# A change to a kernel

A Trainium2 kernel in Tile. Each change is traced through the code before it is run; then its result is given, and at the end why.

## The inputs

From the reference program:

~~~python
D_MODEL = 1024
BATCH = 1
SEQ = 1024
DEPTH = 2
N_MIXERS = 2
CONV_EXPAND = 2
CONV_WIDTH = D_MODEL * CONV_EXPAND
CONV_K = 3
HEAD_DIM = 64
HEADS_PER_GROUP = D_MODEL // HEAD_DIM
DILATED_GROUPS = ((128, 1), (512, 4), (2048, 16))
N_GROUPS = len(DILATED_GROUPS)
ATTN_WIDTH = HEADS_PER_GROUP * HEAD_DIM
QKV_COLS = N_GROUPS * 3 * ATTN_WIDTH
BLOCK = 128
N_BUCKETS = 32
MAX_DISTANCE = 2048
EPS = 1e-6
N_CONV_LAYERS = (DEPTH + 1) // 2
N_ATTN_LAYERS = DEPTH // 2
kernel_name = "hybrid_shortconv_dilated_attn_trunk"
_drawn_inputs = setup_inputs
def setup_inputs(seed: int = 0) -> dict:
    key = jax.random.key(seed)
    ks = jax.random.split(key, 12)
    f32 = jnp.float32
    nc, na = N_CONV_LAYERS, N_ATTN_LAYERS
    x = jax.random.normal(ks[0], (BATCH, SEQ, D_MODEL), f32)
    conv_norm = 1.0 + 0.1 * jax.random.normal(ks[1], (nc, D_MODEL), f32)
    conv_w_in = jax.random.normal(ks[2], (nc, D_MODEL, 4 * CONV_WIDTH), f32) * D_MODEL ** -0.5
    conv_w = jax.random.normal(ks[3], (nc, CONV_K, CONV_WIDTH), f32) * CONV_K ** -0.5
    conv_w_out = jax.random.normal(ks[4], (nc, CONV_WIDTH, D_MODEL), f32) * CONV_WIDTH ** -0.5
    attn_norm = 1.0 + 0.1 * jax.random.normal(ks[5], (na, D_MODEL), f32)
    attn_w_in = jax.random.normal(ks[6], (na, D_MODEL, QKV_COLS + ATTN_WIDTH), f32) * D_MODEL ** -0.5
    attn_q_gain = 1.0 + 0.1 * jax.random.normal(ks[7], (na, N_GROUPS, HEAD_DIM), f32)
    attn_k_gain = 1.0 + 0.1 * jax.random.normal(ks[8], (na, N_GROUPS, HEAD_DIM), f32)
    attn_w_out = jax.random.normal(ks[9], (na, ATTN_WIDTH, D_MODEL), f32) * ATTN_WIDTH ** -0.5
    rel_bias = 0.5 * jax.random.normal(ks[10], (N_BUCKETS, N_GROUPS * HEADS_PER_GROUP), f32)
    return {"x": x, "conv_norm": conv_norm, "conv_w_in": conv_w_in, "conv_w": conv_w,
            "conv_w_out": conv_w_out, "attn_norm": attn_norm, "attn_w_in": attn_w_in,
            "attn_q_gain": attn_q_gain, "attn_k_gain": attn_k_gain, "attn_w_out": attn_w_out,
            "rel_bias": rel_bias}
def setup_inputs(seed=0):
    import zlib
    import numpy as np
    out = dict(_drawn_inputs(seed))
    spreads = {}
    factors = {'attn_norm': 4.017, 'attn_q_gain': 8.0, 'attn_k_gain': 8.0}
    for name, (base, spread) in spreads.items():
        noise = np.random.default_rng([zlib.crc32(name.encode()), seed]).standard_normal(out[name].shape)
        drawn = base * np.exp(spread * noise) if base else spread * noise
        out[name] = __import__('jax').numpy.asarray(drawn.astype(out[name].dtype))
    for name, factor in factors.items():
        out[name] = (out[name] * factor).astype(out[name].dtype)
    return out
~~~

## The kernel

This version passes the check below. Parts that the changes do not touch are left out, as marked.

~~~python
import math
from contextlib import ExitStack
import numpy as np
import concourse.bass as bass
import concourse.tile as tile
from concourse import mybir
from concourse._compat import with_exitstack
F32 = mybir.dt.float32
F32R = mybir.dt.float32r
I32 = mybir.dt.int32
AF = mybir.ActivationFunctionType
OP = mybir.AluOpType
AX = mybir.AxisListType
PSUM = bass.MemoryType.PSUM
DRAM = bass.MemoryType.DRAM
P = 128
D = 1024
S = 1024
KT = D // P
HALF = 512
# ... lines 21 to 24 left out
HP = H // 2
G = 3
# ... lines 27 to 29 left out
def trunk(ctx: ExitStack, tc: tile.TileContext, a, out):
    nc = tc.nc
    consts = ctx.enter_context(tc.tile_pool(name="consts", bufs=1))
    dram = ctx.enter_context(tc.tile_pool(name="dram", bufs=1, space=DRAM))
# ... lines 34 to 36 left out
    def const(name, shape):
        t = consts.tile(shape, F32, name=name)
        later.append((t, name))
# ... lines 40 to 43 left out
    def raw_row(src):
        raw = wp.tile([P, 1024], F32, name="wraw", tag="wraw", bufs=2)
        nc.sync.dma_start(raw, src)
        return raw
    def rsqrt(pool, src, n, name, y=None):
        if y is None:
# ... lines 50 to 59 left out
    ident = const("ident", [P, P])
# ... lines 61 to 63 left out
    gain = const("gain", [P, G, 2])
# ... lines 65 to 72 left out
    sqacc = consts.tile([P, S], F32, name="sqacc")
# ... lines 74 to 76 left out
    def stats(hf, pool, tmp):
        h4 = slice(4 * hf, 4 * hf + 4)
        ps = pool.tile([P, HALF], F32, name="st", tag="st")
        mean_square(tmp, sqacc, ps, 4, lambda t, j: t[:, hf * HALF + j * P:hf * HALF + (j + 1) * P])
        nc.vector.tensor_scalar(ms2[:, h4], ps[:, :4], 1.0 / D, EPS, op0=OP.mult, op1=OP.add)
        rsqrt(tmp, ms2[:, h4], 4, "rt", rtok[:, h4])
    def spread(hf, src, pool):
        cs = slice(hf * HALF, hf * HALF + HALF)
        pb = pool.tile([P, HALF], F32, name="st", tag="st")
        for j in range(4):
            b = hf * 4 + j
            nc.tensor.transpose(pb[:, j * P:(j + 1) * P], src[:, b:b + 1].to_broadcast([P, P]), ident)
        if src is rtok:
            nc.scalar.activation(R1[:, cs], pb, AF.Copy)
        else:
            mt = ftile()
            mc = mt.rearrange("p (c q) -> p c q", q=32)
            nc.vector.transpose(mc, pb.rearrange("p (c q) -> p c q", q=32))
            nc.vector.tensor_scalar(er2[:, hf * 16:(hf + 1) * 16], mc[:, :, 0], 8.0 * EPS, None, op0=OP.mult)
    R1 = sqacc
    x1d = dram.tile([KT, P, S], F32, name="x1d")
    vecd = dram.tile([G, H, 512], F32, name="vecd")
    sk0 = dram.tile([H, P * 385], F32, name="sk0")
    sk1 = dram.tile([H, P * 385], F32, name="sk1")
    sk2 = dram.tile([H, P * 257], F32, name="sk2")
    qkd = dram.tile([HP, G, 2, P, S], F32, name="qkd")
    vd = dram.tile([HP, G, 2, P, HALF], F32, name="vd")
    zd = dram.tile([HP, P, S], F32, name="zd")
    nld = dram.tile([HP, S, 2, 4], F32, name="nld")
    fd = dram.tile([HP, G, 2, S], F32, name="fd")
    ydc = dram.tile([2, NE, P, HALF], F32, name="ydc")
    def half(hf):
        return slice(hf * HALF, hf * HALF + HALF)
    def blk(t, g, b):
        if g == 0:
# ... lines 112 to 118 stand in the diff
            tc.tile_pool(name="pp", bufs=3, space=PSUM) as pp, tc.tile_pool(name="cps", bufs=4, space=PSUM) as cps, tc.tile_pool(name="cst", bufs=1, space=PSUM) as cst:
        R2 = sqacc
        B, X = {}, {}
        def block(slot):
            pool = sle if slot in "ef" else sl
            return pool.tile([P, 4, 2, HALF], F32R, name="blk" + slot, tag="blk" + slot)
        def ftile():
            t = fp.tile([P, HALF], F32, name="f", tag="f", bufs=12)
            return t
        def gtile():
            t = cp.tile([P, HALF], F32, name="g", tag="g", bufs=3)
            return t
        def raw_w(src, parts=1):
            t = wq.tile([P, 1024], F32, name="wr", tag="wr", bufs=2)
            for c in range(parts):
                cs = slice(c * 1024 // parts, (c + 1) * 1024 // parts)
                nc.sync.dma_start(t[:, cs], src[:, cs])
            return t
        def split_w(src):
            t = wq.tile([P, 2, HALF], F32R, name="ws", tag="ws", bufs=8)
            nc.scalar.activation(t[:, 0], src, AF.Copy)
            nc.vector.tensor_tensor(t[:, 1], src, t[:, 0].bitcast(F32), op=OP.subtract)
            return t
        def load_x(hf):
            for kt in range(KT):
                xt = X[hf, kt] = ftile()
                if kt % 4 == 0:
                    B[kt // 4, hf] = block("abfg"[2 * hf + kt // 4])
                nc.sync.dma_start(xt, a["x"][hf, kt])
                if hf == kt == 0:
                    r0 = raw_w(a["conv_w_in"][0, 0], 2)
                hi, lo = (B[kt // 4, hf][:, kt % 4, i] for i in range(2))
                nc.scalar.activation(hi, xt, AF.Copy, scale=g1[:, kt:kt + 1])
                nc.vector.scalar_tensor_tensor(lo, xt, g1[:, kt:kt + 1], hi.bitcast(F32), op0=OP.mult,
# ... lines 153 to 155 left out
                if hf == 0 and kt == 1:
                    W[0].append(split_w(r0[:, HALF:]))
                if hf == 1:
                    square(0, kt)
        def square(hf, kt):
            cs = slice(hf * HALF, hf * HALF + HALF)
            xt = X[hf, kt]
            if kt == 0:
                nc.scalar.activation(sqacc[:, cs], xt, AF.Square)
            else:
                nc.scalar.activation(xt, xt, AF.Square)
                nc.vector.tensor_tensor(sqacc[:, cs], sqacc[:, cs], xt, op=OP.add)
        def mixed(T):
# ... lines 169 to 178 left out
            for i in range(4):
# ... lines 180 to 188 left out
                fourth.append(a21)
# ... lines 190 to 194 left out
        def row_stats(hf):
            cs = slice(hf * HALF, hf * HALF + HALF)
# ... lines 197 to 201 left out
        def row_spread(hf):
            cs = slice(hf * HALF, hf * HALF + HALF)
            rt = rts[hf]
            pb = cst.tile([P, HALF], F32, name="st", tag="st")
            for j in range(4):
                nc.tensor.transpose(pb[:, j * P:(j + 1) * P], rt[:, j:j + 1].to_broadcast([P, P]), ident)
            nc.scalar.activation(R[:, cs], pb, AF.Copy)
            nc.scalar.activation(R2[:, cs], R[:, cs], AF.Square)
# ... lines 210 to 222 left out
        def skew(v, h0):
            sk, w = ((sk0, 384), (sk1, 384), (sk2, 256))[v]
            tc.keep_in_program_order(
                nc.gpsimd.dma_start(sk[h0:h0 + 4].rearrange("h (i m) -> i h m", m=w + 1)[:, :, :w],
                                    vecd[v, h0:h0 + 4][None, :, :w].to_broadcast([P, 4, w])))
        def prepare(s1_, s2_):
            w = {}
            r1, r2 = raw_w(s1_, 2), raw_w(s2_, 2)
            lo_, up_ = slice(0, HALF), slice(HALF, 1024)
# ... lines 232 to 253 left out
        def product(ps, w, b, new, end):
            for k in range(4):
                ws = slice(k * P, k * P + P)
# ... lines 257 to 268 left out
        def strassen(sources, pair, between, made):
# ... lines 270 to 272 left out
            for n in range(len(sources)):
                now = pair(n, w[n])
                nxt = prepare(*sources[n + 1]) if n + 1 < len(sources) else iter(())
                for at, (name, who) in enumerate(((1, now), (2, now), (4, last), (6, now), (5, now), (3, last), (7, now))):
                    if who is not None:
# ... lines 278 to 280 left out
                    if got is not None and len(w) == n + 1:
                        w.append(got)
# ... lines 283 to 285 left out
        with tc.tile_pool(name="rp", bufs=1, side="right") as rp, tc.tile_pool(name="cp", bufs=2, side="right") as cp, \
                tc.manual_schedule(engines={mybir.EngineType.PE}):
            R = rp.tile([P, S], F32, name="R")
            rel = cp.tile([33, G * H], F32, name="rel", tag="rel", bufs=1)
            VB, US, TS, SZ = {}, {}, {}, {}
            def vb_of(e):
                if e not in VB:
                    VB[e] = cp.tile([P, 2 + S], F32, name="vb", tag="vb")
                    nc.gpsimd.memset(VB[e][:, 0:2], 0.0)
                return VB[e]
            def gate_z(e, hf, z):
                nc.scalar.activation(z, z, AF.Silu)
                nc.gpsimd.tensor_tensor(z, z, R[:, half(hf)], op=OP.mult)
                SZ[e, hf] = z
            def taps(e, hf):
                t = gtile()
                o, vb = hf * HALF, VB[e]
                nc.scalar.activation(t, vb[:, o:o + HALF], AF.Copy, scale=cw[:, e, 0:1])
                nc.vector.scalar_tensor_tensor(t, vb[:, o + 1:o + 1 + HALF], cw[:, e, 1:2], t, op0=OP.mult, op1=OP.add)
                nc.vector.scalar_tensor_tensor(t, vb[:, o + 2:o + 2 + HALF], cw[:, e, 2:3], t, op0=OP.mult, op1=OP.add)
# ... lines 306 to 312 left out
            def products(k, hf, pool=cps):
                ps = pool.tile([P, HALF], F32, name="pp", tag="pp")
                for kt in range(KT):
                    w, b = W[k][kt // 4], B[kt // 4, hf]
                    ws = slice(kt % 4 * P, kt % 4 * P + P)
# ... lines 318 to 321 left out
            def evac(e, k, hf, ps):
                cs = half(hf)
                if k == 0:
                    US[e, hf] = ftile()
                    nc.vector.tensor_tensor(US[e, hf], ps, R2[:, cs], op=OP.mult)
                elif k == 1:
                    nc.vector.tensor_tensor(vb_of(e)[:, 2 + hf * HALF:2 + hf * HALF + HALF], ps, US[e, hf], op=OP.mult)
                elif k == 2:
                    z = ftile()
                    nc.vector.tensor_tensor(z, ps, R[:, cs], op=OP.mult)
# ... lines 332 to 374 left out
            def pair(n, w):
# ... lines 376 to 381 left out
                def p2():
# ... lines 383 to 385 left out
                    if pr == 0:
                        nc.gpsimd.tensor_tensor(c11, c11, R2[:, half(0)], op=OP.mult)
                        US[e, 0] = c11
                    else:
                        nc.gpsimd.tensor_tensor(c11, c11, R[:, half(0)], op=OP.mult)
# ... lines 391 to 407 left out
                def p3():
                    product(v["z"], w[3], B[1, 1], False, True)
                    c12 = added(v["z"], v["u2"])
                    if pr == 0:
                        nc.gpsimd.tensor_tensor(c12, c12, R2[:, half(1)], op=OP.mult)
                        nc.vector.tensor_tensor(vb_of(e)[:, 2 + HALF:2 + S], v["c22"], c12, op=OP.mult)
                        taps(e, 1)
                    else:
                        nc.gpsimd.tensor_tensor(c12, c12, R[:, half(1)], op=OP.mult)
# ... lines 417 to 432 left out
        with tc.tile_pool(name="ev", bufs=1, side="right", reuse_waits="tile") as ev, tc.tile_pool(name="xb", bufs=1, side="right", reuse_waits="tile") as xb, \
                tc.tile_pool(name="sm", bufs=2, side="right", reuse_waits="tile") as sm, \
# ... lines 435 to 438 left out
            def parts_of(dst, i, src, scale=None):
                hi, lo = dst[:, i, 0], dst[:, i, 1]
                if scale is None:
                    nc.scalar.activation(hi, src, AF.Copy)
                    nc.vector.tensor_tensor(lo, src, hi.bitcast(F32), op=OP.subtract)
                else:
                    nc.scalar.activation(hi, src, AF.Copy, scale=scale)
                    nc.vector.scalar_tensor_tensor(lo, src, scale, hi.bitcast(F32), op0=OP.mult, op1=OP.subtract)
# ... lines 447 to 455 left out
            def x1_tile(hf, kt):
                t = ftile()
                nc.sync.dma_start(t, x1d[kt, :, half(hf)])
# ... lines 459 to 461 left out
            def chunk(hf, dt, q):
# ... lines 463 to 465 left out
                for k in range(4):
                    ws = slice(k * P, k * P + P)
# ... lines 468 to 470 left out
            def row(hf, dt):
                cs = half(hf)
# ... lines 473 to 476 left out
                nc.gpsimd.dma_start(x1d[dt, :, cs], x1)
# ... lines 478 to 497 left out
                if dt == 0:
                    nc.scalar.activation(sqacc[:, cs], x1, AF.Square)
                else:
                    sq = ftile()
                    nc.scalar.activation(sq, x1, AF.Square)
                    nc.gpsimd.tensor_tensor(sqacc[:, cs], sqacc[:, cs], sq, op=OP.add)
# ... lines 504 to 516 left out
            for hf in range(2):
                for dt in order[:2]:
                    WO[dt, 1] = out_w(dt, 1)
                for q in range(4):
                    for dt in order[:2]:
                        chunk(hf, dt, q)
                for n, dt in enumerate(order):
                    if n > 1:
                        for c in range(2):
                            WO[dt, c] = out_w(dt, c)
                        if hf == 0 and n == KT - 1:
                            next_half(0)
                        for q in range(4):
                            chunk(hf, dt, q)
                            if hf == 0 and n == KT - 1 and q < 3:
                                next_half(q + 1)
                    row(hf, dt)
                    if hf == 1 and n == 2:
                        stats(0, cst, sm)
                    elif hf == 1 and n == 3:
                        spread(0, rtok, cst)
                    elif hf == 1 and n == 4:
                        spread(0, ms2, cst)
            units = [(hp, g) for hp in range(HP) for g in range(G)]
            pairs = []
            for m in range(12):
                pairs += [("qk",) + units[2 * m], ("qk",) + units[2 * m + 1]]
                pairs += [("z", 2 * (m // 3 - 1))] if m in (3, 6) else []
                pairs += [("v", 2 * m)]
            pairs += [("z", 4), ("z", 6)]
            def sources(p):
                if p[0] == "qk":
                    return [a["wqk"][p[1], p[2], i] for i in range(2)]
                if p[0] == "v":
# ... lines 551 to 565 stand in the diff
                kind = p[0]
                v, u = {}, {}
                def got(col, hf, t, ps=None):
                    cs = half(hf)
                    if kind == "qk":
                        if ps is not None:
                            t = copied(ps)
                        u[col, hf] = t
                        if "st" not in u:
                            u["st"] = sm.tile([P, 2, 32], F32, name="st", tag="st")
                        sq = ftile()
                        nc.scalar.activation(sq, t, AF.Square)
                        nc.vector.tensor_reduce(out=u["st"][:, col, hf * 16:(hf + 1) * 16],
                                                in_=sq.rearrange("p (c q) -> p c q", q=32), op=OP.add, axis=AX.X,
# ... lines 580 to 589 stand in the diff
                            nc.vector.tensor_tensor(t, ps, R1[:, cs], op=OP.mult)
                        else:
                            nc.gpsimd.tensor_tensor(t, t, R1[:, cs], op=OP.mult)
                        nc.scalar.activation(t, t, AF.Silu)
                        nc.gpsimd.dma_start(zd[p[1] + col, :, cs], t)
                def norm():
                    pst = cst.tile([P, HALF], F32, name="st", tag="st")
                    nc.tensor.matmul(pst[:, :64], swap, u["st"].rearrange("p w c -> p (w c)"), start=True, stop=True)
                    ag = sm.tile([P, 2, 32], F32, name="ag", tag="ag", bufs=1)
                    nc.vector.scalar_tensor_tensor(ag, pst[:, :64].rearrange("p (w c) -> p w c", w=2), 8.0 / 64,
# ... lines 600 to 607 stand in the diff
                            rb = ftile()
# ... lines 609 to 622 stand in the diff
                    if q:
                        pv = cps.tile([P, 4, P], F32, name="pp", tag="pp")
                    else:
                        pv = cst.tile([P, 4, P], F32, name="st", tag="st")
                    for i in range(4):
                        nc.tensor.transpose(pv[:, i], blk(vt, g, 4 * q + i), ident)
                    o = ftile()
                    if q:
                        nc.vector.tensor_copy(o, pv.rearrange("p a b -> p (a b)"))
                    else:
                        nc.scalar.activation(o, pv.rearrange("p a b -> p (a b)"), AF.Copy)
                    nc.gpsimd.dma_start(vd[hp, g, q], o)
                if kind == "qk":
                    due[n + 2, 0] = [norm]
                elif kind == "v":
                    for i in range(4):
                        due[n + 2, i + 1] = [lambda i=i: turn(i // 2, i % 2)]
                def p1():
                    v["x"] = pp.tile([P, HALF], F32, name="pp", tag="pp")
                    product(v["x"], w[1], B[0, 0], True, True)
                    v["m1"] = copied(v["x"])
                def p2():
                    z = cps.tile([P, HALF], F32, name="pp", tag="pp")
                    product(z, w[2], B[1, 0], True, True)
                    got(0, 0, added(z, v["m1"]))
                def p6():
                    product(v["x"], w[6], T[2], False, True)
                    v["u2"] = copied(v["x"])
                def p5():
                    v["z"] = cps.tile([P, HALF], F32, name="pp", tag="pp")
                    product(v["z"], w[5], T[1], True, True)
                def p7():
                    product(v["x"], w[7], T[3], False, True)
                    got(1, 1, added(v["z"], copied(v["x"])))
# ... lines 657 to 696 left out
    wp = ctx.enter_context(tc.tile_pool(name="wp", bufs=4, reuse_waits="tile"))
    with tc.tile_pool(name="sp", bufs=1, space=PSUM) as sp, tc.tile_pool(name="ptp", bufs=2, space=PSUM) as ptp, \
# ... lines 699 to 701 left out
            tc.tile_pool(name="sm", bufs=2, reuse_waits="tile") as sm, \
            tc.manual_schedule(engines={getattr(mybir.EngineType, e)
                                        for e in ("PE", "DVE", "Activation", "Pool", "SP")}):
        def parts_tile():
            t = ap.tile([P, 2, S], F32R, name="y2", tag="y2", bufs=7)
            return t
        QK, VS, SZ, y2, part = {}, {}, {}, {}, {}
        acc = [ap.tile([P, S], F32, name="acc", tag=f"acc{dt}", bufs=1) for dt in range(KT)]
        def loads(hp, g):
            QK[hp, g] = [ap.tile([P, S], F32, name="qk", tag="qk", bufs=6) for _ in range(2)]
            for i in range(2):
                nc.sync.dma_start(QK[hp, g][i], qkd[hp, g, i])
            if g == 2:
                SZ[hp] = ap.tile([P, S], F32, name="sz", tag="sz", bufs=2)
                nc.sync.dma_start(SZ[hp], zd[hp])
        def load_v(hp, g):
            VS[hp, g] = ap.tile([P, 8, P], F32, name="V", tag="V", bufs=3)
            for q in range(2):
                nc.sync.dma_start(VS[hp, g][:, 4 * q:4 * q + 4].rearrange("p a b -> p (a b)"), vd[hp, g, q])
        banks = [sp.tile([P, 4, P], F32, name="ps", tag=f"ps{i}") for i in range(3)]
        for t in banks:
            nc.vector.memset(t, 0.0)
        turns = [0]
        def scores():
            turns[0] += 1
            return banks[turns[0] % 3]
        O = {}
        flip = [0]
        def copy(dst, src, s):
            flip[0] += 1
            if s == 0 and flip[0] % 4 == 1:
                nc.vector.tensor_copy(dst, src)
            else:
                nc.scalar.activation(dst, src, AF.Copy)
        def attention(hp, g):
            u = {}
# ... lines 738 to 749 stand in the diff
                u["nl"] = sm.tile([P, 8, 4], F32, name="nl", tag="nl", bufs=3)
            def nml(j, s):
                return u["nl"][:, j, s:s + 1], u["nl"][:, j, 2 + s:3 + s]
            def make(js, first):
                c, xs, pts = [], [], []
                def A():
                    if first:
                        begin()
# ... lines 758 to 766 stand in the diff
                        for s, hs in enumerate((lo, up)):
                            out_ = ps[s][:, x0:x0 + nk].rearrange("p a b -> p (a b)")
                            if alone:
                                nc.tensor.matmul(out_, q[hs, b * P:(b + 1) * P], k[hs, kv], start=True, stop=True)
                        if not alone:
                            for h in range(2):
                                for s, hs in enumerate((lo, up)):
                                    nc.tensor.matmul(ps[s][64 * h:64 * h + 64, x0:x0 + 2].rearrange("p a b -> p (a b)")
                                                     [:, 64 * h:64 * h + 192],
# ... lines 776 to 789 stand in the diff
                def B():
                    n = len(c)
                    for s in range(2):
                        pt = ptp.tile([P, 4, P], F32, name="pt", tag="pt")
                        for i in range(n):
                            nc.tensor.transpose(pt[:, i], xs[s][:, c[i][0]], ident)
                        pts.append(ap.tile([P, 4, P], F32, name="pts", tag="pts", bufs=6))
                        copy(pts[s][:, :n], pt[:, :n], s)
                def C():
                    for q in ((0, 1) if g == 2 else (js[0] // 4,)):
                        if js[0] == 0 or (g < 2 and js[0] == 4):
# ... lines 801 to 812 stand in the diff
                            nc.tensor.matmul(po[:, j % 4], V[:, vb, hs], pts[s][:, i], start=f, stop=l)
                    if js[-1] == 7 or (g < 2 and js[-1] == 3):
                        for q in ((0, 1) if g == 2 else (js[0] // 4,)):
                            finish(q)
                return [A, B, C]
# ... lines 818 to 828 stand in the diff
                    for n in range(2):
                        nc.gpsimd.dma_start(nld[hp, :, 1].rearrange("(n s c) e -> n s c e", n=2, c=4)[n],
                                            u["nl"][:, 4 * n:4 * n + 4])
            def weights():
                ml = u["ml"]
                nm = u["nl"][:, :, 0:2]
                f = sm.tile([P, 8, 3, 2], F32, name="f", tag="f", bufs=1)
                mx = sm.tile([P, 8, 1, 2], F32, name="mx", tag="mx", bufs=1)
                nc.vector.tensor_tensor(mx[:, :, 0], ml[:, :, 0, 0:2], ml[:, :, 1, 0:2], op=OP.min)
                nc.vector.tensor_tensor(mx[:, :, 0], mx[:, :, 0], nm, op=OP.min)
                nc.vector.tensor_tensor(f[:, :, 0:2], mx.to_broadcast([P, 8, 2, 2]), ml[:, :, :, 0:2], op=OP.subtract)
                nc.vector.tensor_tensor(f[:, :, 2], mx[:, :, 0], nm, op=OP.subtract)
                nc.scalar.activation(f, f, AF.Exp)
                u["f"] = f, mx
            def shares():
                ml = u["ml"]
                L = u["nl"][:, :, 2:4]
                f, mx = u["f"]
                den = sm.tile([P, 8, 3, 2], F32, name="den", tag="den", bufs=1)
                fo = u["fo"] = sm.tile([P, 3, 2, 8], F32, name="fo", tag="fo", bufs=1)
                nc.vector.tensor_tensor(den[:, :, 0:2], f[:, :, 0:2], ml[:, :, :, 2:4], op=OP.mult)
                nc.vector.tensor_tensor(den[:, :, 2], f[:, :, 2], L, op=OP.mult)
                nc.vector.tensor_tensor(den[:, :, 0], den[:, :, 0], den[:, :, 1], op=OP.add)
                nc.vector.tensor_tensor(mx[:, :, 0], den[:, :, 0], den[:, :, 2], op=OP.add)
# ... lines 853 to 859 stand in the diff
                    nc.gpsimd.dma_start(fb[hs], fd[hp, w, s][None, :].to_broadcast([64, S]))
            def scale(w):
                nc.vector.tensor_tensor(O[hp, w], O[hp, w], u["fb", w], op=OP.mult)
            def add(w):
                nc.gpsimd.tensor_tensor(O[hp, 1], O[hp, 1], O[hp, w], op=OP.add)
            def gate():
                nc.vector.tensor_tensor(SZ[hp], O[hp, 1], SZ[hp], op=OP.mult)
            def high():
                y2[hp] = parts_tile()
                nc.scalar.activation(y2[hp][:, 0], SZ[hp], AF.Copy)
            def low():
                nc.vector.tensor_tensor(y2[hp][:, 1], SZ[hp], y2[hp][:, 0].bitcast(F32), op=OP.subtract)
            def wide():
                for w in (2, 1, 0):
                    t = u["wide", w] = ap.tile([P, S], F32, name="qk", tag="qk", bufs=6)
                    t = t.rearrange("p (r s d) -> p r s d", r=8, s=2)
                    src = u["fo"][:, w].rearrange("p s r -> p r s")[:, :, :, None].to_broadcast([P, 8, 2, 64])
                    if w == 1:
                        nc.scalar.activation(t, src, AF.Copy)
# ... lines 879 to 890 stand in the diff
                    for w in (2, 1, 0):
                        nc.vector.tensor_tensor(O[hp, w][:, h], O[hp, w][:, h], u["fb", w], op=OP.mult)
                elif i == 1:
                    for w in (2, 0):
                        nc.vector.tensor_tensor(O[hp, 1][:, h], O[hp, 1][:, h], O[hp, w][:, h], op=OP.add)
                    nc.vector.tensor_tensor(z, O[hp, 1][:, h], z, op=OP.mult)
                    if hf == 0:
                        y2[hp] = [ap.tile([P, S], F32R, name="qk", tag="qk", bufs=6) for _ in range(2)]
                    nc.scalar.activation(y2[hp][0][:, h], z, AF.Copy)
                else:
# ... lines 901 to 907 stand in the diff
            end = steps[-1]
            end.setdefault(0 if g == 2 else 1, []).append(store)
            if g == 2:
                if hp == HP - 1:
                    steps[-2][3] = steps[-2].pop(LC)
                    end[3] = end.pop(LC)
                    todo = [(2, shares), (2, wide), (3, lambda: spread_last(0)), (3, lambda: last(0, 0)),
                            (3, lambda: last(0, 1))]
                    ending.update(turn=end.pop(LB)[0], weights=weights, spread=spread_last, last=last)
                else:
                    todo = [(LB, weights), (3, shares), (3, store_shares), (3, lambda: spread(2)),
                            (3, lambda: spread(1)), (3, lambda: spread(0)), (8, lambda: scale(2)),
                            (9, lambda: scale(1)), (9, lambda: add(2)), (10, lambda: scale(0)),
                            (10, lambda: add(0)), (12, gate), (12, high), (13, low)]
                for lag, f in todo:
                    end.setdefault(lag, []).append(f)
            return steps, prefetch
        LB, LC = 2, 4
        LD = 13
        W, ending = {}, {}
        def dense(ps, kts, dt, hf, first, last):
            ws, cs = slice(dt * P, dt * P + P), half(hf)
            for kt in kts:
                whi, wlo = W[kt][:, 0], W[kt][:, 1]
                hi, lo = y2[kt] if kt == HP - 1 else (y2[kt][:, 0], y2[kt][:, 1])
                nc.tensor.matmul(ps, whi[:, ws], hi[:, cs], start=first and kt == kts[0], stop=False)
                nc.tensor.matmul(ps, whi[:, ws], lo[:, cs], start=False, stop=False)
                nc.tensor.matmul(ps, wlo[:, ws], hi[:, cs], start=False, stop=last and kt == kts[-1])
        raws = {}
        def fetch(kt):
            raws[kt] = raw_row(a["wo"][kt])
        def split(kt):
            W[kt] = parts_tile()
# ... lines 941 to 943 left out
        def residual(dt, hf):
            nc.sync.dma_start(acc[dt][:, half(hf)], x1d[dt, :, half(hf)])
        def bank(name):
            if name in ("pd", "po"):
                return (pp1 if name == "pd" else opp).tile([P, HALF], F32, name=name, tag=name)
            t = scores() if name == "ps" else ptp.tile([P, 4, P], F32, name=name, tag=name)
            return t.rearrange("p a b -> p (a b)")
        sums = []
        def some(kts, dt, hf, name):
            ps = bank(name)
            dense(ps, kts, dt, hf, True, True)
            sums.append((ps, acc[dt][:, half(hf)]))
# ... lines 956 to 959 left out
        steps, at = [], {}
        for un in units:
# ... lines 962 to 967 left out
        tiles = [(dt, hf) for hf in range(2) for dt in range(KT)]
        def when(k, f, *x):
            begins.setdefault(k, []).append(lambda: f(*x))
        for un, (k, prefetch) in at.items():
            when(max(0, k - 2), load_v, *un)
        for i, (dt, hf) in enumerate(tiles):
            when(6 + 2 * i, residual, dt, hf)
        for r in range(3):
            k0 = at[2 * r + 2, 0][0] + LD
            k = k0
            for i, (dt, hf) in enumerate(tiles):
# ... lines 979 to 981 left out
                if i >= 14:
                    name = "po"
                extra.setdefault(k, []).append(lambda r=r, dt=dt, hf=hf, name=name:
# ... lines 985 to 1004 left out
                f()
            k += 1
        def close(ps, dt, hf):
            x = acc[dt][:, half(hf)]
            nc.vector.tensor_tensor(x, ps, x, op=OP.add)
            nc.sync.dma_start(out[dt, :, half(hf)], x)
        last = ending["last"]
        add_sums()
        first = [(dt, hf, bank(name)) for (dt, hf), name in zip(tiles, ("pt", "pt", "po", "po", "pd"))]
        for dt, hf, ps in first:
            dense(ps, (6,), dt, hf, True, False)
        ending["spread"](1)
        last(1, 0)
        last(0, 2)
        for dt, hf, ps in first:
            dense(ps, (7,), dt, hf, False, True)
        last(1, 1)
        for dt, hf, ps in first[:2]:
            close(ps, dt, hf)
        last(1, 2)
        for dt, hf, ps in first[2:]:
            close(ps, dt, hf)
        for i, (dt, hf) in enumerate(tiles[5:]):
            ps = bank(("ps", "ps", "ps", "pt", "pt", "po", "po", "pd", "ps", "ps", "ps")[i])
            dense(ps, (6, 7), dt, hf, True, True)
            close(ps, dt, hf)
def t5_bucket(dist):
    d = np.maximum(dist, 1).astype(np.float32)
    large = 16 + (np.log(d / np.float32(16)) / np.float32(math.log(2048 / 16)) * np.float32(16)).astype(np.int32)
    return np.where(dist < 16, dist, np.minimum(large, 31))
def onehots():
    oh = np.zeros((G, 33, 512), np.float32)
    m = np.arange(512)
    n = 127 - m
# ... lines 1039 to 1045 stand in the diff
    return oh
def blocks(w, kt, n):
    k, c = w.shape
    return np.ascontiguousarray(w.reshape(k // (kt * P), kt, P, c // n, n).transpose(3, 0, 2, 1, 4)
                                .reshape(c // n, k // (kt * P), P, kt * n))
def kernel(x, conv_norm, conv_w_in, conv_w, conv_w_out, attn_norm, attn_w_in, attn_q_gain, attn_k_gain, attn_w_out,
           rel_bias):
    import concourse.bacc as bacc
    from concourse.bass_utils import run_bass_kernel_spmd
    f = np.ascontiguousarray
    xT = np.asarray(x)[0].T
    wi = np.asarray(conv_w_in)[0].reshape(D, 4, NE, P)
    aw = np.asarray(attn_w_in)[0]
    qkv = aw[:, :G * 3 * D].reshape(D, G, 3, D)
    sw = np.zeros((P, P), np.float32)
    for p in range(P):
        sw[p, (p // 64) * 64 + p % 32] = 1.0
        sw[p, (p // 64) * 64 + 32 + p % 32] = 1.0
    arrays = {
        "x": f(xT.reshape(KT, P, 2, HALF).transpose(2, 0, 1, 3)),
        "conv_norm": f(np.asarray(conv_norm)[0].reshape(KT, P).T),
        "attn_norm": f(np.asarray(attn_norm)[0].reshape(KT, P).T),
        "conv_w_in": f(wi[:, [2, 1, 3, 0]].reshape(KT, P, 4, NE, P).transpose(3, 2, 1, 0, 4).reshape(NE, 4, P, D)),
        "conv_w": f(np.asarray(conv_w)[0].reshape(3, NE, P).transpose(2, 1, 0)),
        "conv_w_out": blocks(np.asarray(conv_w_out)[0], 8, P),
        "wqk": f(qkv[:, :, 0:2].reshape(KT, P, G, 2, HP, P).transpose(4, 2, 3, 1, 0, 5).reshape(HP, G, 2, P, D)),
        "wv": f(qkv[:, :, 2].reshape(KT, P, G, HP, P).transpose(3, 2, 1, 0, 4).reshape(HP, G, P, D)),
        "wz": blocks(aw[:, G * 3 * D:], 8, P)[:, 0],
        "wo": f(np.asarray(attn_w_out)[0].reshape(KT, P, D)),
        "gain": f(np.tile(np.stack([np.asarray(attn_q_gain)[0], np.asarray(attn_k_gain)[0]], 1), (1, 1, 2))
                  .transpose(2, 0, 1)),
        "rel_bias": f(np.asarray(rel_bias)),
        "onehot": onehots(),
        "ident": np.eye(P, dtype=np.float32),
# ... lines 1080 to 1084 left out
    o = nc.dram_tensor("out_x", (KT, P, S), F32, kind="ExternalOutput").ap()
# ... lines 1086 to 1088 left out
    return f(r.results[0]["out_x"].reshape(D, S).T).reshape(1, S, D)
~~~

## The check

Each version is built for the chip and then run in the instruction-level simulator with its race detector on. The run must end, and the outputs must be finite and agree with the reference within bounds. A version can fail by a data race, a semaphore race, a deadlock, NaN or inf, wrong values, a read of memory that it has not written, or a refusal by the build. The simulator fills memory that was never written with NaN and refuses most reads of bytes that still belong to an earlier tile. Tile gives a tile its slot at its first write; tiles of one tag take their slots in the order in which the code first writes them, while other ready work may be reordered; a deadlock over slots is found when the kernel is built. The race detector takes semaphore waits and drains, with what follows from them, as order. Queue order serves between TensorE's matmuls and transposes, except in the row-tile case below; on another engine it does not order a compute instruction's write after an earlier compute instruction's read, whatever the distance. It also counts as data races, when nothing orders them, two engines on one PSUM bank and 32-partition quadrant, reads included; two matmuls from different row tiles of one tiling mode into one bank and quadrant; and two Pool instructions in which different Q7 cores both read or both write the same 16 partitions, the cores being counted from each operand's start partition. A wait on an engine's compute instruction covers its earlier compute instructions. Most reads of SBUF or PSUM bytes last written under another tensor's name are refused, padding included.

## Change 1, to the kernel above

~~~diff
--- before.py
+++ after.py
@@ -112,7 +112,7 @@
             return t[:, b * P:(b + 1) * P]
         if g == 1:
             return t.rearrange("p (n s c) -> p c n s", n=2, c=4)[:, b // 2, b % 2]
-        return t.rearrange("p (i r) -> p r i", r=8)[:, b]
+        return t[:, b * P:(b + 1) * P]
     with tc.tile_pool(name="wq", bufs=1) as wq, tc.tile_pool(name="sle", bufs=1) as sle, \
             tc.tile_pool(name="sl", bufs=1) as sl, \
             tc.tile_pool(name="fp", bufs=1, side="right") as fp, \
@@ -551,15 +551,12 @@
                     return [a["wv"][units[p[1] + i]] for i in range(2)]
                 return [a["wz"][p[1] + i] for i in range(2)]
             space = {}
-            outs = [0]
             def spare():
                 if not space:
                     space["t"] = block("c").rearrange("p a b c -> p (a b c)").bitcast(F32)
                 return space["t"]
-            def out_tile():
-                outs[0] += 1
-                o = 2 * S + outs[0] % 4 * HALF
-                return spare()[:, o:o + HALF]
+            def out_tile(which):
+                return spare()[:, 2 * S + which * S:3 * S + which * S]
             due = {}
             def pair(n, w):
                 p = pairs[n]
@@ -580,10 +577,12 @@
                                                 apply_transpose=True)
                     elif kind == "v":
                         vt = spare()[:, col * S + hf * HALF:col * S + hf * HALF + HALF]
-                        if ps is not None:
-                            nc.vector.tensor_tensor(vt, ps, R1[:, cs], op=OP.mult)
-                        else:
-                            nc.gpsimd.tensor_tensor(vt, t, R1[:, cs], op=OP.mult)
+                        eng, t, r = (nc.vector, ps, R1[:, cs]) if ps is not None else (nc.gpsimd, t, R1[:, cs])
+                        if units[p[1] + col][1] == 2:
+                            vt = spare()[:, col * S:col * S + S].rearrange("p (r x i) -> p i x r", r=4, x=4)
+                            vt = vt[:, hf * 32:hf * 32 + 32]
+                            t, r = (y.rearrange("p (i x r) -> p i x r", x=4, r=4) for y in (t, r))
+                        eng.tensor_tensor(vt, t, r, op=OP.mult)
                     else:
                         if ps is not None:
                             t = ftile()
@@ -600,8 +599,6 @@
                                                    er2[:, None, :].to_broadcast([P, 2, 32]), op0=OP.mult, op1=OP.add)
                     ri = rsqrt(sm, ag.rearrange("p w c -> p (w c)"), 64, "ri")
                     hp, g = p[1:]
-                    c = (1, 4, 8)[g]
-                    m = HALF // c
                     for hf in range(2):
                         for which in range(2):
                             raw = u[which, hf]
@@ -609,14 +606,19 @@
                             nc.vector.transpose(rb.rearrange("p (c q) -> p c q", q=32),
                                                 ri[:, which * 32 + hf * 16:which * 32 + (hf + 1) * 16, None]
                                                 .to_broadcast([P, 16, 32]))
-                            o = out_tile()
-                            nc.vector.scalar_tensor_tensor(o.rearrange("p (c s) -> p s c", c=c),
-                                                           raw.rearrange("p (s c) -> p s c", c=c),
-                                                           gain[:, g, which:which + 1],
-                                                           rb.rearrange("p (s c) -> p s c", c=c),
+                            o = out_tile(which)
+                            if g == 2:
+                                o = o.rearrange("p (c i) -> p i c", c=16)[:, hf * 32:hf * 32 + 32]
+                                raw, rb = (y.rearrange("p (i c) -> p i c", c=16) for y in (raw, rb))
+                            else:
+                                c = (1, 4)[g]
+                                m = HALF // c
+                                o = o.rearrange("p (c s) -> p s c", c=c)[:, hf * m:hf * m + m]
+                                raw, rb = (y.rearrange("p (s c) -> p s c", c=c) for y in (raw, rb))
+                            nc.vector.scalar_tensor_tensor(o, raw, gain[:, g, which:which + 1], rb,
                                                            op0=OP.mult, op1=OP.mult)
-                            nc.gpsimd.dma_start(qkd[hp, g, which].rearrange("p (c s) -> p c s", c=c)
-                                                [:, :, hf * m:(hf + 1) * m], o.rearrange("p (c s) -> p c s", c=c))
+                    for which in range(2):
+                        nc.gpsimd.dma_start(qkd[hp, g, which], out_tile(which))
                 def turn(col, q):
                     hp, g = units[p[1] + col]
                     vt = spare()[:, col * S:col * S + S]
@@ -738,12 +740,15 @@
             lo, up = slice(0, 64), slice(64, 128)
             def prefetch():
                 bt = []
-                n = 128 if g == 2 else 256
                 sk, w = ((sk0, 384), (sk1, 384), (sk2, 256))[g]
                 for s in range(2):
                     b0 = ap.tile([P, 256], F32, name="bt", tag="bt", bufs=6)
-                    nc.sync.dma_start(b0[:, :n], sk[2 * hp + s, 127:127 + P * w]
-                                        .rearrange("(i m) -> i m", m=w)[:, :n])
+                    rows = sk[2 * hp + s, 127:127 + P * w].rearrange("(i m) -> i m", m=w)
+                    if g == 2:
+                        for hs in (lo, up):
+                            nc.sync.dma_start(b0[hs, :64], rows[:64, :64])
+                    else:
+                        nc.sync.dma_start(b0, rows[:, :256])
                     bt.append(b0)
                 u["bt"] = bt
             def begin():
@@ -758,9 +763,19 @@
                     q, k = QK[hp, g]
                     ps = [scores() for _ in range(2)]
                     todo = []
-                    for n, j in enumerate(js):
-                        alone = g == 2 or (j == 0 if g == 0 else j < 4)
-                        x0, nk = (n if g == 2 else 2 * n), 1 if alone else 2
+                    flat = [t.rearrange("p a b -> p (a b)") for t in ps]
+                    for n, j in enumerate(js) if g == 2 else ():
+                        for h in range(2):
+                            cols = slice((8 * h + j) * 64, (8 * h + j) * 64 + 64)
+                            for s, hs in enumerate((lo, up)):
+                                nc.tensor.matmul(flat[s][64 * h:64 * h + 64, n * 64:n * 64 + 64], q[hs, cols],
+                                                 k[hs, cols], start=True, stop=True)
+                        todo.append((slice(n * 64, n * 64 + 64), j, slice(0, 64)))
+                        if n % 2 == 0:
+                            c.append((n // 2, j, 2 * j, True, True))
+                    for n, j in enumerate(js) if g < 2 else ():
+                        alone = j == 0 if g == 0 else j < 4
+                        x0, nk = 2 * n, 1 if alone else 2
                         b = 2 * (j % 4) + j // 4 if g == 1 else j
                         vb = [b] if alone else [b - 1, b]
                         kv = slice(vb[0] * P, (b + 1) * P)
@@ -776,14 +791,14 @@
                                                      q[hs, b * P + 64 * h:b * P + 64 * h + 64],
                                                      k[hs, kv.start + 64 * h:kv.start + 64 * h + 192],
                                                      start=True, stop=True)
-                        todo.append((x0, nk, j, slice(0 if nk == 2 or g == 2 else 128, 256 if nk == 2 or g < 2 else 128)))
+                        todo.append((slice(x0 * P, (x0 + nk) * P), j, slice(0 if nk == 2 else 128, 256)))
                         c.extend((x0 + i, j, vb[i], i == 0, i == nk - 1) for i in range(nk))
                     for s in range(2):
                         xs.append(ap.tile([P, 4, P], F32, name="xs", tag="xs", bufs=6))
-                        for x0, nk, j, bs in todo:
+                        for cols, j, bs in todo:
                             nm, L = nml(j, s)
-                            x = xs[s][:, x0:x0 + nk].rearrange("p a b -> p (a b)")
-                            nc.vector.tensor_tensor_reduce(out=x, in0=ps[s][:, x0:x0 + nk].rearrange("p a b -> p (a b)"),
+                            x = xs[s].rearrange("p a b -> p (a b)")[:, cols]
+                            nc.vector.tensor_tensor_reduce(out=x, in0=flat[s][:, cols],
                                                            in1=u["bt"][s][:, bs], op0=OP.add, op1=OP.min, scale=-1.0,
                                                            scalar=3e38, accum_out=nm)
                             nc.scalar.activation(x, x, AF.Exp, bias=nm, scale=-1.0, accum_out=L)
@@ -801,12 +816,14 @@
                             u["po", q] = opp.tile([P, HALF], F32, name="po", tag="po")
                     V = VS[hp, g]
                     for i, (x, j, vb, f, l) in enumerate(c):
-                        for s, hs in enumerate((lo, up)):
-                            if g == 2:
-                                for q in range(2):
-                                    nc.tensor.matmul(u["po", q][hs].rearrange("p (i r) -> p r i", r=8)[:, j],
-                                                     V[:, vb, hs], pts[s][:, i, q * 64:q * 64 + 64], start=f, stop=l)
-                                continue
+                        for a in range(2) if g == 2 else ():
+                            for s, hs in enumerate((lo, up)):
+                                for h in range(2):
+                                    rows = slice(64 * h, 64 * h + 64)
+                                    nc.tensor.matmul(u["po", h][hs, (vb + a) * 64:(vb + a) * 64 + 64],
+                                                     V[rows, vb + a, hs], pts[s][rows, i, 64 * a:64 * a + 64],
+                                                     start=True, stop=True)
+                        for s, hs in enumerate((lo, up)) if g < 2 else ():
                             po = u["po", j // 4][hs]
                             po = po.rearrange("p (s c) -> p c s", c=4) if g == 1 else \
                                 po.rearrange("p (b t) -> p b t", b=4)
@@ -818,11 +835,16 @@
             def finish(q):
                 if q == 0:
                     O[hp, g] = ap.tile([P, S], F32, name="o", tag="o", bufs=5)
-                nc.vector.tensor_copy(O[hp, g][:, half(q)], u["po", q])
+                if g == 2:
+                    nc.vector.tensor_copy(O[hp, g].rearrange("p (i a h r) -> p h r a i", a=2, h=2, r=4)[:, q],
+                                          u["po", q].rearrange("p (r a i) -> p r a i", r=4, a=2))
+                else:
+                    nc.vector.tensor_copy(O[hp, g][:, half(q)], u["po", q])
             def store():
                 if g == 2:
                     u["ml"] = sm.tile([P, 8, 2, 4], F32, name="ml", tag="ml", bufs=1)
-                    nc.gpsimd.dma_start(u["ml"], nld[hp].rearrange("(i r) g e -> i r g e", r=8))
+                    for a, hs in enumerate((lo, up)):
+                        nc.gpsimd.dma_start(u["ml"][hs], nld[hp].rearrange("(i a r) g e -> a i r g e", a=2, r=8)[a])
                 elif g == 0:
                     nc.gpsimd.dma_start(nld[hp, :, 0].rearrange("(b t) e -> t b e", b=8), u["nl"])
                 else:
@@ -853,7 +875,8 @@
                 nc.vector.reciprocal(mx, mx)
                 nc.vector.tensor_tensor(fo.rearrange("p w s r -> p r w s"), f, mx.to_broadcast([P, 8, 3, 2]), op=OP.mult)
             def store_shares():
-                nc.gpsimd.dma_start(fd[hp].rearrange("w s (i r) -> i w s r", r=8), u["fo"])
+                for a, hs in enumerate((lo, up)):
+                    nc.gpsimd.dma_start(fd[hp].rearrange("w s (i a r) -> a i w s r", a=2, r=8)[a], u["fo"][hs])
             def spread(w):
                 fb = u["fb", w] = fbp.tile([P, S], F32, name="fb", tag="fb") if w else sqacc
                 for s, hs in enumerate((lo, up)):
@@ -879,12 +902,12 @@
                     else:
                         nc.vector.tensor_copy(t, src)
             def spread_last(hf):
-                hs = slice(64 * hf, 64 * hf + 64)
                 for w in (2, 1, 0):
                     fb = u["fb", w] = scores().rearrange("p a b -> p (a b)")
+                    mine = ident.rearrange("p (a h i) -> p h a i", a=2, h=2)[:, hf]
                     for r in range(8):
-                        nc.tensor.transpose(fb.rearrange("p (i r) -> p r i", r=8)[:, r],
-                                            u["wide", w][hs, r * P:r * P + P], ident[hs, hs])
+                        nc.tensor.matmul(fb.rearrange("p (i a r) -> p r a i", a=2, r=8)[:, r],
+                                         u["wide", w][:, r * P:r * P + P], mine, start=True, stop=True)
             def last(hf, i):
                 h, z = half(hf), SZ[hp][:, half(hf)]
                 if i == 0:
@@ -901,7 +924,7 @@
                     nc.vector.tensor_tensor(y2[hp][1][:, h], z, y2[hp][0][:, h].bitcast(F32), op=OP.subtract)
             steps = []
             for q in range(2):
-                for js in ([[4 * q, 4 * q + 1, 4 * q + 2, 4 * q + 3]] if g == 2 else
+                for js in ([[2 * q, 2 * q + 4, 2 * q + 1, 2 * q + 5]] if g == 2 else
                            [[4 * q, 4 * q + 1], [4 * q + 2, 4 * q + 3]]):
                     st = make(js, not steps)
                     steps.append({lag: [f] for lag, f in zip((0, LB, LC), st)})
@@ -1039,7 +1062,7 @@
     for v, (step, dil, ok) in enumerate([
             (255 - m, 1, m < 383),
             (255 - m, 4, m < 383),
-            (n // 2, 16, (m < 255) & (n % 2 == 0))]):
+            (n, 16, m < 255)]):
         ok = ok & (step >= 0) & (step <= 128)
         row = np.where(ok, t5_bucket(np.clip(step, 0, 128) * dil), 32)
         oh[v, row, m] = 1.0
~~~

### Trace

1. The diff, hunk by hunk.
 - `blk`: group 2 now returns contiguous 128-column blocks of `vt`.
 - `out_tile(which)`: two 1024-column regions of `spare()` replace four rotating 512-column ones.
 - `got`, kind "v": group 2 writes `vt` permuted.
 - `norm`: group 2 uses 16 classes, both halves land in one region, and one DMA goes out per `which`.
 - `prefetch`: a 64x64 bias goes to both partition halves of tag "bt".
 - `A`: group 2 scores become 64x64 matmuls into `banks`; `todo` carries column slices.
 - `C`: group 2 PV matmuls have K=64 and go to `u["po", h]`.
 - `finish`, `store`, `store_shares`: new token permutations.
 - `spread_last`: a matmul with a strided identity replaces the transpose.
 - The `js` lists and the onehot row of group 2 change.

2. Spare space. `block("c")` is [P, 4, 2, 512], so 4096 words. `vt` uses `col * S` up to 2048. `out_tile(0)` is 2048:3072 and `out_tile(1)` is 3072:4096, in bounds and disjoint. In `norm`, hf 0 and hf 1 write before `nc.gpsimd.dma_start(qkd[hp, g, which], out_tile(which))`. For g=2, `"p (c i) -> p i c"` has i=64; hf 0 takes i 0..31 and hf 1 takes 32..63, for all 16 c, so all 1024 columns are written. For g=1, c=4 and m=128; s runs to 256, so two slices of 128 fill it. For g=0, m=512. The next unit's overwrite of a region still being read by the DMA is a dependence through the same tile, which Tile tracks. Closed.

3. Q/K layout. Input column of a half is `(i c)` with c=16, so token 16i+c lands at column 64c+i. `A` reads `cols = (8h+j)*64`: j=0,h=0 gives 0:64; j=5,h=1 gives 832:896; j=7,h=1 gives 960:1024. Each 64-wide run is one class. Correct.

4. Score banks and row tiles. Could two row tiles meet in one bank? `flat[s][64h:64h+64, n*64:...]` takes `q[hs, cols]` with `hs` chosen by s, so row tile s goes only to bank `ps[s]`, and h picks the column tile. Two successive `scores()` calls give different banks of three. On a bank's later use by the other row tile, the DVE read by `tensor_tensor_reduce` stands between, and Tile's waits order both sides of it. The writes cover 4*64=256 columns on both partition halves, and `todo` reads exactly these. No accumulation is open, so `start=True` clearing the bank's bits loses nothing, by the Trainium skill's PSUM page. Closed.

5. Bias. `rows` reads flat 127+256i+k, that is 257i+(127-i+k), so m=127-i+k. For i,k in 0..63, m is 64..190, inside the 256 written columns, never the gap at 256. n=127-m=i-k, and the onehot row is `(n, 16, m < 255)`: negative n is masked, otherwise distance 16n. That is the causal dilation-16 rule inside one class. Both halves of `b0[:, :64]` are written, and `bs` is `slice(0, 64)`. Nothing beyond column 64 is read in group 2. Closed.

6. Transposes. js for q=0 is [0,4,1,5], so n=0,1 fill block 0 and n=2,3 block 1; `c` is (0,0,0) and (1,1,2). For q=1, js=[2,6,3,7] and `c` is (0,2,4),(1,3,6). After `B`, `pts` row 64u+key belongs to j+4u, and column 64w+query to h=w, so the class is 8w+4u+j. Only i<2 of `pts` is copied, and `C` reads only i<2. Do unwritten columns reach the transpose? Block 0 and block 1 are columns 0:256 of `xs`, all written by the in-place Exp. Closed.

7. V layout. `vt` viewed `(r x i)` with r=4, x=4 gets token 16i+4x+r at column 256r+64x+i. Block 2r+(x//2), rows 64*(x%2)+i after the transpose, holds class 4x+r. With x=2a+h this is 8a+4h+r. `C` uses `V[rows, vb + a, hs]` with vb=2j, rows by h, and `pts[s][rows, i, 64a:64a+64]`: class 8a+4h+j. Equal to step 6 with u=h, w=a. For example, j=3,a=1,h=1 is block 7, rows 64..127, class 15. The two halves are written by DVE or Pool to disjoint i ranges, with shapes [P,32,4,4] on all three operands; DVE carries three free dims in `weights` as well, in `mx.to_broadcast([P, 8, 2, 2])`. Pool reads `t` and `R1`, both SBUF, since the PSUM branch selects `nc.vector`. Closed.

8. PV banks. Here row tiles are new: h picks rows and also the tile `u["po", h]`; two live tiles never share a bank. s picks the column tile through `hs`. So one bank sees one row tile. Columns `(2j+a)*64`, j 0..3, a 0..1, fill 0:512, on both partition halves. Allocation happens at `js[0] == 0`, the first step; the second has js[0]=2 and does not reallocate. `finish` fires on `js[-1] == 7`; the first step ends in 5 and skips it. Each region is written once with start and stop. Closed.

9. `finish`. The destination `(i a h r)` with `[:, q]` is token 16i+8a+4q+r; the source `(r a i)` is column 128r+64a+i = (2r+a)*64+i. Equal to steps 7 and 8. Shapes are [P,4,2,64] on both sides. Both halves of `O` are complete only after q=0 and q=1, and both run in the same call before `scale` or `last`.

10. Statistics. In `A`, `nml(j, s)` for partition 64h+i is token 16i+8h+j. `store` loads `ml[hs]` from `"(i a r) g e -> a i r g e"`: partition 64a+i, r, token 16i+8a+r. Same map. `store_shares` writes `fd` by the same map, and its two DMAs cover all tokens. All eight j occur over the two js lists, so `nl` is fully written before `weights`. Closed.

11. `spread_last`. `mine` at (a,i) selects partition 64a+32hf+i. The output column `(i a r)` is 16i+8a+r, so the token within the half is right: 16(32hf+i) = 512hf+16i. The operands are `wide` [128,128], `mine` [128,2,32] and output [128,2,32] in one 512-word bank. K is now 128, a full tile, and all of `wide` was written from `fo` on 128 partitions. Zeros times finite shares add nothing. `fb` covers 8*64=512 columns. Closed.

12. Names. Does the loop variable `a` hide the input dictionary? It is local to `C`, `store` and `store_shares`, whose printed bodies never index inputs with it. In `got`, `t` and `r` are local too. In `norm`, `c` and `m` are set before use in the else branch. `flat` is defined for g<2 too, and `x0*P:(x0+nk)*P` equals the old slice. Stale bank columns for g<2 hold finite scores under the same bank tile. Closed.

13. Slots. The counts of "bt", "xs", "pts", "po" and "o" tiles per step are unchanged, and so is the order of their first writes and last reads, so no new slot cycle arises. The constants of the omitted pool lines are not needed for that.

14. Weighing: no fault was found. The riskiest new access is the K=64 PV matmul with two row tiles. It closes on `u["po", h][hs, ...]`, which gives each row tile its own bank, with step 7's class equality behind its values. The forecast is a pass, with residual doubt over operand-dimension rules in the builder.

Verdict before the run: it passes the check (chance of passing: 86 in 100).

### Result

The version passed the check. It also gave the right result on a Trainium2 chip.

## Why change 1 passed

A near version failed with a data race:

~~~text
PsumBankConflict: PSUM bank conflict (core 0): PE WRITE(ps_13329) and the earlier PE WRITE(ps_13329) both use PSUM bank 1, partitions 0-31, and nothing orders them: the earlier instruction is PE instruction #9248 and engine PE is only synchronized with PE instructions through #9203. PSUM collision: two Tensor Engine matmuls from different row tiles (stationary operands at SBUF partitions 0 and 64, tiling mode 32x128) write the same PSUM bank quadrant (partitions 0-127 and 0-127) without ordering. The PE array runs different row tiles of one tiling mode concurrently; on trn2 this is NRT error 1004 (PSUM_COLLISION) at 4 or more fp32 columns per matmul and silently wrong sums at 1-2 columns.
[cut]
~~~

From that version to this one:

~~~diff
--- before.py
+++ after.py
@@ -905,9 +905,8 @@
                 for w in (2, 1, 0):
                     fb = u["fb", w] = scores().rearrange("p a b -> p (a b)")
+                    mine = ident.rearrange("p (a h i) -> p h a i", a=2, h=2)[:, hf]
                     for r in range(8):
-                        for a in range(2):
-                            hs = slice(64 * a + 32 * hf, 64 * a + 32 * hf + 32)
-                            nc.tensor.transpose(fb.rearrange("p (i a r) -> p a r i", a=2, r=8)[:, a, r],
-                                                u["wide", w][hs, r * P:r * P + P], ident[hs, hs])
+                        nc.tensor.matmul(fb.rearrange("p (i a r) -> p r a i", a=2, r=8)[:, r],
+                                         u["wide", w][:, r * P:r * P + P], mine, start=True, stop=True)
             def last(hf, i):
                 h, z = half(hf), SZ[hp][:, half(hf)]
~~~

The place most likely to break is `spread_last`, where eight products fill one `fb` bank. The deciding rule is in the message and in the Trainium skill's PSUM page: matmuls from different row tiles of one tiling mode may not write one bank and quadrant unordered, and queue order does not order them.

The near version looped `for a in range(2)` and transposed from `hs = slice(64 * a + 32 * hf, 64 * a + 32 * hf + 32)`. With hf=0 the operands start at partitions 0 and 64 with 32 rows, which fits the message's "partitions 0 and 64, tiling mode 32x128". The message names only `ps_13329`, but `fb` is a `scores()` bank, and these transposes are the only lines that differ from the version that passed, so they are the pair. Each wrote 32 columns, above the message's threshold of 4.

This version reads all 128 rows of `u["wide", w]` against the strided `mine`, so every write into `fb` uses the full array and one row tile. The identity columns 64a+32hf+i pick both row groups inside one matmul. The kernel before the change had `hs = slice(64 * hf, 64 * hf + 64)`, one row tile per `fb`.

Within one step the other half-height matmuls keep row tiles apart by bank: scores by `ps[s]`, values by `u["po", h]`; on a score bank's later use by the other row tile, the DVE read stands between, as step 4 says.

The trace in hindsight. The forecast was right. Step 11 decided it: "K is now 128, a full tile" is what the near version lacked, though the step did not connect it with the row-tile rule. Steps 4 and 8 closed the same rule for the scores and the value products, and step 14 ranked the latter as riskiest. Recounted: class 8a+4h+j agrees in steps 6, 7 and 9, m runs 64 to 190, and `fb` covers 512 columns. The pass and the chip result settle step 14's doubt over operand dimensions. Step 13 leaned on unchanged tile counts and an unchanged order of first writes and last reads, with the pool lines left out.

To carry over. When a change splits a TensorE operand over several partition ranges, list the row tile (operand start partition), the tiling mode and the bank of every write; two row tiles of one tiling mode in one bank and quadrant need an order, separate banks or one full-height matmul instead.
